# A change to a kernel

A Trainium2 kernel in raw Bass. Each change is traced through the code before it is run; then its result is given, and at the end why.

## The inputs

From the reference program:

~~~python
D_MODEL = 1024
BATCH = 1
SEQ = 256
DEPTH = 1
GDN_HEADS = 8
GDN_DK = 128
GDN_DV = 128
GDN_CONV = 4
GDN_CHUNK = 64
DIL_PATTERN = ((128, 1), (512, 4), (2048, 16))
DIL_HEADS_PER_GROUP = 4
DIL_HD = 128
DIL_BLOCK = 128
N_EXPERTS = 64
TOP_K = 8
N_GROUPS = 8
TOPK_GROUPS = 4
D_EXPERT = 256
D_SHARED = 256
ROUTE_SCALE = 2.5
MOE_TOKEN_BLOCK = 512
EPS = 1e-6
GDN_QK_W = GDN_HEADS * GDN_DK
GDN_V_W = GDN_HEADS * GDN_DV
N_DIL_GROUPS = len(DIL_PATTERN)
DIL_HEADS = N_DIL_GROUPS * DIL_HEADS_PER_GROUP
DIL_W = DIL_HEADS * DIL_HD
DIL_OUT_W = DIL_HEADS_PER_GROUP * DIL_HD
SPLIT_WIDTHS = (GDN_QK_W, GDN_QK_W, GDN_V_W, GDN_V_W, GDN_HEADS, GDN_HEADS,
                DIL_W, DIL_W, DIL_W, D_MODEL, D_MODEL)
IN_W = sum(SPLIT_WIDTHS)
SPLIT_OFFSETS = tuple(sum(SPLIT_WIDTHS[:i + 1]) for i in range(len(SPLIT_WIDTHS) - 1))
DEPTH_2 = 2
N_MIXERS = 2
N_META = 16
N_HEADS = 8
HEAD_DIM = D_MODEL // (2 * N_HEADS)
V_DIM = 2 * HEAD_DIM
CONV_WIDTH = 3
CONV_GROUPS = 8
def setup_inputs(seed=0):
    out = dict(first_inputs(seed))
    for name, value in second_inputs(seed + 1).items():
        if name != "x":
            out[name + "_2"] = value
    return out
def setup_inputs(seed=0):
    import zlib
    import numpy as np
    out = dict(_drawn_inputs(seed))
    spreads = {}
    factors = {'dil_q_norm_g': 3.562, 'dil_k_norm_g': 3.084}
    for name, (base, spread) in spreads.items():
        noise = np.random.default_rng([zlib.crc32(name.encode()), seed]).standard_normal(out[name].shape)
        drawn = base * np.exp(spread * noise) if base else spread * noise
        out[name] = __import__('jax').numpy.asarray(drawn.astype(out[name].dtype))
    for name, factor in factors.items():
        out[name] = (out[name] * factor).astype(out[name].dtype)
    return out
~~~

## The kernel

This version passes the check below. Parts that the changes do not touch are left out, as marked.

~~~python
from contextlib import ExitStack
import concourse.bass as bass
import numpy as np
from concourse import mybir
ALU = mybir.AluOpType
ACT = mybir.ActivationFunctionType
AX = mybir.AxisListType
F32 = mybir.dt.float32
F32R = mybir.dt.float32r
P = 128
D = 1024
KB = 8
T = 256
META = 16
L = T + META
NH = 8
NSLOT = 4
NG = 3
NE = 64
DFF = 4096
EPS = 1e-6
BIG = 1e30
LAM0 = 0.2
RAW = 4
SMALL = [("c", 8), ("b_ada", 48), ("g_mix", 8), ("g_ffn", 8), ("conv", 96), ("gdn_g", 1),
         ("dq_g", 1), ("dk_g", 1), ("norm2", 64), ("conv2", 24), ("subln", 1),
         ("a_log", 8), ("dt", 8), ("rbias", 64)]
LEVELS = [1, 2, 4, 8, 16, 32, 64]
CONST = {"cn": [("ident", 128), ("ones", 128), ("tri", 128), ("eps", 1)],
# ... lines 30 to 32 left out
def columns(table):
    at, out = 0, {}
    for name, n in table:
        out[name] = (at, n)
        at += n
    return out, at
# ... lines 39 to 42 left out
    def low(a, b, s):
        return (a // (2 * s) == b // (2 * s)) & (a // s % 2 == 1) & (b // s % 2 == 0)
    def dil(q, k, g):
        dist = q - k
        ok = (dist >= 0) & ((dist <= 128) if g == 0 else (dist % (4 if g == 1 else 16) == 0))
        return np.where(ok, 0.0, -BIG)
    def away(q0, nk):
        dist = (i + q0) - np.arange(nk)[None, :]
        return np.where(dist >= 0, -dist, -BIG)
# ... lines 52 to 58 left out
class Tok:
    def __init__(self, q, n):
        self.q, self.n, self.used = q, n, False
class Queue:
    def __init__(self, name, sem):
        self.name, self.sem, self.ops = name, sem, []
    def add(self, fn, waits):
        t = Tok(self, len(self.ops))
        for w in waits:
            if w is not None:
                w.used = True
        self.ops.append((fn, [w for w in waits if w is not None], t))
        return t
    def number(self):
        n = 0
        for _, _, t in self.ops:
            if t.used and t.q is self:
                n += 1
            t.value = n
    def emit(self, eng):
        seen = {}
        for fn, waits, t in self.ops:
# ... lines 81 to 92 left out
class DmaLine:
    def __init__(self, sem):
        self.sem, self.count = sem, 0
    def start(self, queue, out, in_, waits):
        self.count += 16
        t = Tok(self, self.count)
        t.value = self.count
        queue.add(lambda e: e.dma_start(out, in_).then_inc(self.sem, 16), waits)
        return t
class Buf:
    def __init__(self, ap):
        self.ap, self._free, self.held = ap, [], False
    def __getitem__(self, k):
        return self.ap[k]
    @property
    def free(self):
        return self._free
    @free.setter
    def free(self, toks):
        self._free, self.held = list(toks), False
class Ring:
    def __init__(self, aps):
        self.bufs, self.n = [Buf(a) for a in aps], 0
    def take(self):
        for _ in self.bufs:
            b = self.bufs[self.n % len(self.bufs)]
            self.n += 1
            if not b.held:
                b.held = True
                return b
        raise AssertionError("every buffer is held")
def stream_plan():
    out = [("w_ada", n) for n in range(8)]
    for p in range(4):
        for j, n in enumerate((p, 4 + p, 8 + p, 12 + p)):
            out += [("w_in", n), ("w_ada", 8 + 4 * p + j)]
    out += [("w_in", n) for n in range(34, 42)]
    out += [("w_in", 16 + n + o) for o in range(2) for n in range(0, 18, 2)]
    out += [("w_up_gdn", n) for n in range(4)] + [("w_up_dil", n) for n in range(2)] + [("w_out", n) for n in range(4)]
    for e in range(NE + 1):
        out += [("w_eg", e), ("w_eu", e)]
        if e:
            out.append(("w_ed", e - 1))
    out.append(("w_ed", NE))
    for p in range(4):
        out += [("w_in2", p), ("w_in2", 4 + p), ("w_in2", 8 + p)]
    for i in range(2):
        out += [("w_out2", 4 * i + n) for n in range(4)]
        out += [("w_up2", 16 * i + n) for n in range(16)] + [("w_down2", 16 * i + n) for n in range(16)]
        if i == 0:
            out += [("w_in2", 12 + 4 * j + p) for p in range(4) for j in range(3)]
    return out
def weave(mains, side, num, den):
    n = 0
    mains = list(mains)
    while mains:
        for g in list(mains):
            if next(g, mains) is mains:
                mains.remove(g)
                continue
            n += num
            while n >= den:
                n -= den
                next(side, None)
def drain(g):
    for _ in g:
        pass
def program(nc, ins, out):
# ... lines 161 to 163 left out
    with ctx:
        def sb(name, cols, dt=F32, scope=ctx):
            return scope.enter_context(nc.sbuf_tensor(name, [P, cols], dt))
        def sbr(name, cols, scope=ctx):
            return sb(name + "_h", cols, F32R, scope)[:, :], sb(name + "_l", cols, F32R, scope)[:, :]
        def sem(name):
            return ctx.enter_context(nc.semaphore(name))
        pe, act, dve, pool, sp = (Queue(n, sem("s_" + n)) for n in ("pe", "act", "dve", "pool", "sp"))
        psum = [ctx.enter_context(nc.psum_tensor(f"ps{i}", [P, 512], F32)) for i in range(8)]
        raw = sb("wraw", RAW * 2048)
        sm_t = sb("sm", nsm)
        cn_t = sb("cn", ncn)
        R = sb("R", KB * L)[:, :].rearrange("p (k t) -> p k t", k=KB)
        HH, HL = (a.rearrange("p (k t) -> p k t", k=KB) for a in sbr("H", KB * L))
        YR = sbr("Y", KB * L)
        wpair = [sbr(f"w{i}", 2048) for i in range(2)]
        def sm(name, a=0, n=None):
            o, w = SM[name]
            return sm_t[:, o + a:o + a + (w - a if n is None else n)]
        def cn(name, a=0, n=None):
            o, w = CN[name]
            return cn_t[:, o + a:o + a + (w - a if n is None else n)]
        ident, ones = cn("ident"), cn("ones")
        def fetch(name, scope, waits):
            table, total = columns(CONST[name])
            t_ = sb("k" + name, total, scope=scope)
            def get(n):
                o, w = table[n]
                return t_[:, o:o + w]
            get.tok = DmaLine(sem("s_" + name)).start(sp, t_[:, :], ins[name], waits)
            return get
        def fetch_all(name, cols, scope, waits):
            t_ = sb("k" + name, cols, scope=scope)[:, :]
            return t_, DmaLine(sem("s_" + name)).start(sp, t_, ins[name], waits)
        misc = [DmaLine(sem(f"s_m{i}")) for i in range(4)]
        t_sm = misc[1].start(act, sm_t[:, :], ins["small"], [])
        t_x = misc[2].start(act, R, ins["x"], [])
        t_cn = misc[0].start(act, cn_t[:, :], ins["cn"], [])
        plan = stream_plan()
        lines = [DmaLine(sem(f"s_w{i}")) for i in range(RAW)]
        raws = [Buf(raw[:, i * 2048:(i + 1) * 2048]) for i in range(RAW)]
        state = {"at": 0, "loaded": 0, "split": 0, "pairs": 0, "used": 0}
        units = {}
        def source(name, n):
            if n == NE and name in ("w_eg", "w_eu", "w_ed"):
                return ins[{"w_eg": "w_sg", "w_eu": "w_su", "w_ed": "w_sd"}[name]]
            return ins[name][n]
        class Unit:
            pass
        def f32(ap):
            return ap.bitcast(F32)
        def weights(*key):
            halve()
            n = state["at"]
            assert plan[n] == key, (plan[n], key)
            state["at"] += 1
            while state["loaded"] < min(len(plan), n + RAW):
                m = state["loaded"]
                b = raws[m % RAW]
                u = units[m] = Unit()
                u.raw, u.k = b, b.ap.rearrange("p (k n) -> p k n", k=KB)
                u.tok = lines[m % RAW].start(sp, b.ap, source(*plan[m]), b.free)
                state["loaded"] += 1
            m = state["split"]
            while m < min(len(plan), n + RAW) and n >= 7:
                if plan[m][0] != "w_ada":
                    if state["pairs"] - state["used"] == 2:
                        break
                    u = units[m]
                    i = state["pairs"] % 2
                    state["pairs"] += 1
                    u.h, u.l = wpair[i]
                    before = pair_free[i]
                    th = copy(act, u.h, u.raw.ap, [u.tok] + before)
                    u.i = i
                    rest.append((u, th, before))
                m += 1
            state["split"] = m
            return units.pop(n)
        pair_free = [[], []]
        rest = []
        def halve():
            while rest:
                u, th, before = rest.pop(0)
                u.split = tt(dve, u.l, u.raw.ap, f32(u.h), ALU.subtract, [th] + before)
                u.raw.free = [u.split]
        def used_up(u, t):
            if hasattr(u, "i"):
                pair_free[u.i] = [t]
                state["used"] += 1
            else:
                u.raw.free = [t]
        def block_of(u, k, c0, n=P, parts=KB):
            w = 2048 // parts
            return u.h[:, k * w + c0:k * w + c0 + n], u.l[:, k * w + c0:k * w + c0 + n]
        def mm(out_ap, pairs, waits, start=True, stop=True, skip=False):
            def f(e):
                n = len(pairs)
                for i, (a, b) in enumerate(pairs):
                    r = e.matmul(out_ap, a, b, start=start and i == 0, stop=stop and i == n - 1,
                                 skip_group_check=skip)
                return r
            return pe.add(f, waits)
        def mm3(out_ap, pairs, waits, start=True, stop=True, skip=False):
            ab = []
            for (ah, al), (bh, bl) in pairs:
                ab += [(ah, bh), (ah, bl), (al, bh)]
            return mm(out_ap, ab, waits, start, stop, skip)
        def two(pair, *idx):
            return pair[0][idx], pair[1][idx]
        def tr(out_ap, in_ap, waits, n=P):
            return pe.add(lambda e: e.transpose(out_ap, in_ap, cn_t[0:n, CN["ident"][0]:CN["ident"][0] + n]), waits)
        def actf(o, i, func, waits, **kw):
            return act.add(lambda e: e.activation(o, i, func, **kw), waits)
        def tt(q, o, a, b, op, waits):
            return q.add(lambda e: e.tensor_tensor(o, a, b, op), waits)
        def ts(q, o, a, s1, s2, op0, op1, waits):
            if s2 is None:
                return q.add(lambda e: e.tensor_scalar(o, a, s1, None, op0), waits)
            return q.add(lambda e: e.tensor_scalar(o, a, s1, s2, op0, op1), waits)
        def stt(o, a, s, b, op0, op1, waits):
            return dve.add(lambda e: e.scalar_tensor_tensor(out=o, in0=a, scalar=s, in1=b, op0=op0, op1=op1), waits)
        def copy(q, o, a, waits):
            if q is act:
                return actf(o, a, ACT.Copy, waits)
            return q.add(lambda e: e.tensor_copy(o, a), waits)
        def recip(o, a, waits):
            return dve.add(lambda e: e.reciprocal(o, a), waits)
        def memset(q, o, v, waits):
            return q.add(lambda e: e.memset(o, v), waits)
        def rmax(o, a, ax, waits):
            return dve.add(lambda e: e.tensor_reduce(o, a, ax, ALU.max), waits)
        banks = Ring([p[:, :] for p in psum])
        eps = cn("eps")
        s1r = Ring([sb(f"st{i}", 512)[:, :] for i in range(4)])
        def rstd(src, n, scale, waits):
            b = s1r.take()
            t1 = actf(b[:, 0:n], src, ACT.Sqrt, list(waits) + b.free + [t_cn], bias=eps, scale=scale)
            t2 = recip(b[:, 0:n], b[:, 0:n], [t1])
            return b, t1, t2
        def split(oh, ol, src, waits, low=pool):
            th = copy(act, oh, src, waits)
            return tt(low, ol, src, f32(oh), ALU.subtract, [th] + list(waits))
        sqr = Ring([sb(f"sq{i}", 512)[:, :] for i in range(3)])
        tfr = Ring([sb(f"tf{i}", 512)[:, :] for i in range(3)])
        class Stats:
            def __init__(self, n):
                self.bk, self.n, self.k = banks.take(), n, 0
            def add(self, a, tok):
                s, n, k = sqr.take(), self.n, self.k
                w = [tok] + s.free
                if k % 3 == 0:
                    t = actf(s[:, 0:n], a, ACT.Square, w)
                else:
                    t = tt(pool if k % 3 == 2 else dve, s[:, 0:n], a, a, ALU.mult, w)
                self.t = mm(self.bk[:, 0:n], [(ones, s[:, 0:n])], [t, t_cn] + self.bk.free, start=k == 0, stop=k == KB - 1)
                s.free = [self.t]
                self.k += 1
            def done(self):
                assert self.k == KB
                rs, ta, tb = rstd(self.bk[:, 0:self.n], self.n, 1.0 / D, [self.t])
                self.bk.free = [ta]
                return rs, tb
        def scaled(x, c0, rs, t_src, gcol, put, t_g=None):
            n = L - c0
            rs, tb = rs
            out_t = []
            for k in range(KB):
                f = tfr.take()
                t = stt(f[:, 0:n], x[:, k, c0:L], gcol(k), rs[:, 0:n], ALU.mult, ALU.mult, [tb, t_g, t_src[k]] + f.free)
                r, f.free = put(k, f[:, 0:n], t)
                out_t.append(r)
            rs.free = [t]
            return out_t
        def to_h(c0, rs, t_src, gcol, shift=None, t_g=None):
            def put(k, f, t):
                h, l = HH[:, k, c0:L], HL[:, k, c0:L]
                if shift is not None:
                    t = ts(dve, f, f, shift(k), None, ALU.add, None, [t])
                th = copy(act, h, f, [t])
                tl = tt(pool, l, f, f32(h), ALU.subtract, [th])
                return tl, [tl]
            return scaled(R, c0, rs, t_src, gcol, put, t_g)
        csl = sb("csl", 8)
        mod = sb("mod", 48)
        s1g = sb("s1g", 8)
        gb = sb("gb", 160)
        lm = sb("lm", 8)
        str_ = Ring([sb(f"sms{i}", 8)[:, :] for i in range(6)])
        t_cs = actf(csl[:, :], sm("c"), ACT.Silu, [t_sm])
        def ada(n, bk, at):
            w = weights("w_ada", n)
            if n < 8:
                ta = ts(dve, w.k[:, 0, :], w.k[:, 0, :], csl[:, 0:1], None, ALU.mult, None, [w.tok, t_cs])
                for k in range(1, 6):
                    ta = stt(w.k[:, k, :], w.k[:, k, :], csl[:, k:k + 1], w.k[:, k - 1, :], ALU.mult, ALU.add, [ta])
                for k in (6, 7):
                    tb = actf(w.k[:, k, :], w.k[:, k, :], ACT.Copy, [w.tok, t_cs], scale=csl[:, k:k + 1])
                for m in range(2):
                    t = mm(bk[:, at + m:at + m + 1], [(w.k[:, k, m * P:(m + 1) * P], ones[:, 0:1]) for k in (6, 7, 5)],
                           [ta, tb, t_cn] + bk.free)
            else:
                for m in range(2):
                    t = mm(bk[:, at + m:at + m + 1], [(w.k[:, k, m * P:(m + 1) * P], csl[:, k:k + 1]) for k in range(KB)],
                           [w.tok, t_cs] + bk.free)
            used_up(w, t)
            if n < 8:
                return t
            t2 = tt(dve, mod[:, 2 * n:2 * n + 2], bk[:, at:at + 2], sm("b_ada", 2 * n, 2), ALU.add, [t, t_sm])
            return t2
        st = Stats(T)
        for k in range(KB):
            st.add(R[:, k, META:L], t_x)
        rs0 = st.done()
        bk = banks.take()
        for n in range(8):
            t_mod1 = ada(n, bk, 2 * n)
        t_mod1 = tt(dve, mod[:, 0:16], bk[:, 0:16], sm("b_ada", 0, 16), ALU.add, [t_mod1, t_sm])
        bk.free = [t_mod1]
        t = ts(dve, s1g[:, :], mod[:, 8:16], 1.0, None, ALU.add, None, [t_mod1])
        t_s1g = tt(dve, s1g[:, :], s1g[:, :], sm("g_mix"), ALU.mult, [t])
        t_h = to_h(META, rs0, [t_x] * KB, lambda k: s1g[:, k:k + 1], shift=lambda k: mod[:, k:k + 1], t_g=t_s1g)
        HX = (HH[:, :, META:L], HL[:, :, META:L])
        def proj(w, m, o, waits, x=HX, tx=None, k0=0, k1=KB):
            for k in range(k0, k1):
                t = mm3(o, [(block_of(w, k, m * P), two(x, slice(None), k, slice(None)))],
                        [w.split, tx[k] if tx else None] + (list(waits) if k == 0 else []), start=k == 0, stop=k == KB - 1)
            return t
        def unit2(key, waits, x=HX, tx=None):
            w = weights(*key)
            bk = banks.take()
            for m in range(2):
                for k in (0, 4):
                    t = proj(w, m, bk[:, m * T:(m + 1) * T], bk.free if m == 0 else [], x=x, tx=tx, k0=k, k1=k + 4)
                    if (m, k) == (0, 4):
                        halve()
                    if (m, k) != (1, 4):
                        yield None
            used_up(w, t)
            yield bk, t
        sd = ExitStack()
        sg = ExitStack()
        qkvz = [Buf(sb(f"qkvz{i}", 2048, scope=sd if i < 2 else sg)[:, :].rearrange("p (b t) -> p b t", b=8)) for i in range(4)]
        GA, GB = qkvz[0].ap, qkvz[1].ap
        cg = fetch("cg", sg, [])
        conv = sm("conv").rearrange("p (b j) -> p b j", b=24)
        def project_pair(p, S):
            B = qkvz[p]
            S["B"] = B.ap
            for j in range(4):
                for r in unit2(("w_in", 4 * j + p), [], tx=t_h):
                    if r is None:
                        yield
                bk, t = r
                ys = B[:, 2 * j:2 * j + 2, :]
                if j == 3:
                    t2 = actf(ys, bk.ap.rearrange("p (m t) -> p m t", m=2), ACT.Silu, [t] + B.free)
                    bk.free = [t2]
                    S["z"] = t2
                else:
                    for m in range(2):
                        b = 8 * j + 2 * p + m
                        x = bk[:, m * T:(m + 1) * T]
                        y = B[:, 2 * j + m, :]
                        tc = ts(dve, y, x, conv[:, b, 3:4], None, ALU.mult, None, [t, t_sm] + B.free)
                        for i in range(1, 4):
                            tc = stt(y[:, i:T], x[:, 0:T - i], conv[:, b, 3 - i:4 - i], y[:, i:T], ALU.mult, ALU.add, [tc])
                    bk.free = [tc]
                    S["qkv"[j]] = actf(ys, ys, ACT.Silu, [tc])
                a = banks.take()
                a.free = [ada(8 + 4 * p + j, a, 0)]
                S["mod"] = a.free[0]
                yield
            for j in range(2):
                ys = B[:, 2 * j:2 * j + 2, :]
                s = sqr.take()
                s2 = s.ap.rearrange("p (m t) -> p m t", m=2)
                t = actf(s2, ys, ACT.Square, [S["qk"[j]]] + s.free)
                bk = banks.take()
                tm = mm(bk[:, :], [(ones, s[:, :])], [t] + bk.free)
                s.free = [tm]
                rs, ta, tb = rstd(bk[:, :], 512, 1.0, [tm])
                bk.free = [ta]
                t = stt(ys, ys, float(P) ** -0.5 if j == 0 else 1.0, rs.ap.rearrange("p (m t) -> p m t", m=2), ALU.mult, ALU.mult, [tb])
                rs.free = [t]
                S["qk"[j]] = t
# ... lines 450 to 457 left out
        YH = tuple(a[:, 0:2048].rearrange("p (h t) -> p h t", h=8) for a in YR)
        t_y = [None] * 8
        def bc4(x):
            return x.unsqueeze(1).to_broadcast([P, 4, P])
        def b4(bank):
            return bank.ap.rearrange("p (m j) -> p m j", m=4)
        def delta(p, S0):
            B = S0["B"]
            def cols(b, i):
                return B[:, b, i * P:(i + 1) * P]
# ... lines 468 to 473 left out
            for n, (m, i) in enumerate(mats):
                t_kk = mm(kk[:, n * P:(n + 1) * P], [(k_(m, i), k_(m, i))], [tk] + kk.free)
            for n, (m, i) in enumerate(mats):
                h = 2 * p + m
# ... lines 478 to 482 left out
            UO, PB, QK = A, X, D2
# ... lines 484 to 556 left out
            A.free = AT.free = M.free = X.free = [t_n, t_m, t_uo]
            def small(dst, lhs, rhs, waits, lfree, q=act):
                bu = banks.take()
                a = mm(bu[:, 0:P], [(lhs, rhs)], list(waits) + bu.free)
                c = copy(q, dst.ap, bu[:, 0:P], [a] + dst.free)
                bu.free = [c]
                for f in lfree:
                    f.free = [a]
                return a, c
# ... lines 566 to 620 left out
        def gate(first, G, tg, war):
            for u in range(4):
                for r in unit2(("w_in", first + u), [], tx=t_h):
                    if r is None:
                        yield
                bk, t = r
                c = actf(G[:, 2 * u:2 * u + 2, :], bk.ap.rearrange("p (m t) -> p m t", m=2), ACT.Sigmoid, [t] + war)
                bk.free = [c]
                tg[u] = c
                yield
# ... lines 631 to 641 left out
        bk = banks.take()
# ... lines 643 to 651 left out
        bk.free = [t2]
# ... lines 653 to 660 left out
        bk = banks.take()
# ... lines 662 to 665 left out
        bk.free = [t10]
# ... lines 667 to 670 left out
        def more_pairs():
            yield from project_pair(2, Ss[2])
            yield from project_pair(3, Ss[3])
        def both_gates():
            yield from gate(34, GA, t_ga, qkvz[0].free)
            yield from gate(38, GB, t_gb_, qkvz[1].free)
# ... lines 677 to 708 left out
        YB = tuple(a.rearrange("p (h t) -> p h t", h=4) for a in sbr("YB", 1024, se))
        sf = ExitStack()
        QD = sb("QD", 6144, scope=sf)[:, :].rearrange("p (b t) -> p b t", b=24)
        VD = sb("VD", 3072, scope=sf)[:, :].rearrange("p (t n) -> p t n", t=2)
# ... lines 713 to 804 left out
        def project_set(o):
            yield from project_dil([o, o + 2, o + 4, o + 6, o + 8, o + 10])
            yield from project_v([o, o + 2, o + 4])
# ... lines 808 to 860 left out
        CT = sb("CT", T, scope=sx)[:, :]
# ... lines 862 to 864 left out
        bk = banks.take()
# ... lines 866 to 871 left out
        bk.free = [t]
# ... lines 873 to 898 left out
        bk = banks.take()
        for i in range(2):
            t = tr(bk[0:64, i * P:(i + 1) * P], cmb[:, i, :], [t_c] + bk.free)
        t_ct = copy(dve, CT[0:64, :], bk[0:64, 0:T], [t])
        bk.free = [t_ct]
        acc = banks.bufs[0:4]
# ... lines 905 to 910 left out
        for b in acc:
            assert not b.held
        def down(e, i, ta):
            w = weights("w_ed", e)
            ah, al = arr[i]
            for j in range(KB):
                bi = j // 2
                t = mm3(acc[bi][:, (j % 2) * T:(j % 2 + 1) * T],
                        [(block_of(w, f, j * P, parts=2), (ah[:, f * T:(f + 1) * T], al[:, f * T:(f + 1) * T])) for f in range(2)],
                        [ta, w.split] + acc[bi].free, start=(e == 0 and j % 2 == 0), stop=(e == NE), skip=True)
            used_up(w, t)
            arr_free[i] = [t]
            return t
        prev = None
        for e in range(NE + 1):
            bg, bu = mb.take(), mb.take()
            w = weights("w_eg", e)
            for f in range(2):
                tg = proj(w, f, bg[:, f * T:(f + 1) * T], bg.free, tx=t_h2)
            used_up(w, tg)
            w = weights("w_eu", e)
            if e < NE:
                bc, cb = mb.take(), cbs.take()
                tcb = mm(bc[:, 0:T], [(cn_t[0:64, CN["ident"][0] + e:CN["ident"][0] + e + 1].to_broadcast([64, P]), CT[0:64, :])],
                         [t_ct] + bc.free)
                tcc = copy(act, cb[:, 0:T], bc[:, 0:T], [tcb] + cb.free)
                bc.free = [tcc]
            for f in range(2):
                tu = proj(w, f, bu[:, f * T:(f + 1) * T], bu.free, tx=t_h2)
            used_up(w, tu)
            a = afr.take()
            t1 = actf(a.ap, bg[:, :], ACT.Silu, [tg] + a.free)
            bg.free = [t1]
            if prev is not None:
                down(*prev)
            a3 = a.ap.rearrange("p (f t) -> p f t", f=2)
# ... lines 947 to 951 left out
            i = e % 2
            t3 = split(arr[i][0], arr[i][1], a.ap, [t2] + arr_free[i])
            a.free = [t3]
            prev = (e, i, t3)
        t_acc = down(*prev)
        for j in range(KB):
            t_r[j] = stt(R[:, j, META:L], acc[j // 2][:, (j % 2) * T:(j % 2 + 1) * T], mod[:, 40 + j:41 + j], R[:, j, META:L],
                         ALU.mult, ALU.add, [t_acc])
            acc[j // 2].free = [t_r[j]]
        st = Stats(L)
        for j in range(KB):
            st.add(R[:, j, :], t_r[j])
# ... lines 964 to 966 left out
        MT = sb("MT", KB * L, scope=s2)[:, :].rearrange("p (b t) -> p b t", b=KB)
        HF = (HH, HL)
        OT = tuple(a.rearrange("p (b t) -> p b t", b=KB) for a in YR)
        QT = [(0, 16), (16, 128), (144, 128)]
        def one(bk):
            return bk[:, 0:L]
        def add_mix(rs, t_src, gi, c0, st=None):
            def put(k, f, t):
                t = tt(pool, R[:, k, c0:L], R[:, k, c0:L], f, ALU.add, [t])
                if st is not None:
                    st.add(R[:, k, c0:L], t)
                return t, [t]
            return scaled(MT, c0, rs, t_src, lambda k: n2[:, gi, k:k + 1], put)
        def mixer_out(layer, tx):
            toks = []
            sm_ = Stats(L)
            for u in range(4):
                w = weights("w_out2", 4 * layer + u)
                for m in range(2):
                    bk = banks.take()
                    t = proj(w, m, one(bk), bk.free, x=OT, tx=tx)
                    c = copy(act if m else dve, MT[:, 2 * u + m, :], one(bk), [t])
                    bk.free = [c]
                    toks.append(c)
                    sm_.add(MT[:, 2 * u + m, :], c)
                used_up(w, t)
            st_ = Stats(L)
            return add_mix(sm_.done(), toks, 4 * layer + 1, 0, st_), st_
        def mlp(layer, tr_, rs, c0):
            th = to_h(0, rs, tr_, lambda k: n2[:, 4 * layer + 2, k:k + 1])
            n = L - c0
            sc_ = ExitStack()
            X2 = tuple(a.rearrange("p (b t) -> p b t", b=32) for a in sbr(f"X{layer}", 32 * L, sc_))
            toks = []
            for u in range(16):
                w = weights("w_up2", 16 * layer + u)
                for m in range(2):
                    bk = banks.take()
                    t = proj(w, m, bk[:, 0:n], bk.free, x=(HH[:, :, c0:L], HL[:, :, c0:L]), tx=th)
                    halve()
                    b = 2 * u + m
                    f = tfr.take()
                    c = actf(f[:, 0:n], bk[:, 0:n], ACT.Relu, [t] + f.free)
                    c2 = tt(dve, f[:, 0:n], f[:, 0:n], bk[:, 0:n], ALU.mult, [c])
                    bk.free = [c2]
                    c3 = split(X2[0][:, b, c0:L], X2[1][:, b, c0:L], f[:, 0:n], [c2])
                    f.free = [c3]
                    toks.append(c3)
                used_up(w, t)
            dt_ = []
            sm_ = Stats(n)
            for g in range(4):
                bks = [banks.take(), banks.take()]
                for kc in range(4):
                    w = weights("w_down2", 16 * layer + 4 * g + kc)
                    for m in range(2):
                        for k in range(KB):
                            t = mm3(bks[m][:, 0:n], [(block_of(w, k, m * P), two(X2, slice(None), 8 * kc + k, slice(c0, L)))],
                                    [w.split, toks[8 * kc + k]] + bks[m].free, start=kc == 0 and k == 0, stop=kc == 3 and k == KB - 1)
                    used_up(w, t)
                for m in range(2):
                    c = copy(act if m else dve, MT[:, 2 * g + m, c0:L], bks[m][:, 0:n], [t])
                    bks[m].free = [c]
                    dt_.append(c)
                    sm_.add(MT[:, 2 * g + m, c0:L], c)
            sc_.close()
            st_ = None if layer else Stats(L)
            return add_mix(sm_.done(), dt_, 4 * layer + 3, c0, st_), st_
        t_hh = to_h(0, st.done(), t_r, lambda k: n2[:, 0, k:k + 1])
        sa = ExitStack()
# ... lines 1037 to 1042 left out
        s.free = [t]
        t = actf(lm[:, 0:2], lm[:, 0:2], ACT.Exp, [t])
        t = tt(dve, lm[:, 2:3], lm[:, 0:1], lm[:, 1:2], ALU.subtract, [t])
        t_lam = ts(dve, lm[:, 2:3], lm[:, 2:3], LAM0, None, ALU.add, None, [t])
        t_sub = ts(dve, lm[:, 3:4], sm("subln"), 1.0 - LAM0, None, ALU.mult, None, [t_sm])
        QK2 = sb("QK2", 16 * L, scope=sa)[:, :].rearrange("p (b t) -> p b t", b=16)
        VV = sb("VV", 3072, scope=sa)[:, :].rearrange("p (t n) -> p t n", t=3)
        ps_ = Ring([sb(f"pp{i}", 544, scope=sa)[:, :].rearrange("p (c k) -> p c k", c=2) for i in range(3)])
        at_ = Ring([sb(f"at{i}", 384, scope=sa)[:, :].rearrange("p (j q) -> p j q", j=3) for i in range(2)])
        t_over = t_acc
        t_vz = memset(pool, VV[:, 0, :], 0.0, [t_over, t_r[7]])
# ... lines 1054 to 1061 left out
        def project_heads(p):
            for j in range(2):
                w = weights("w_in2", 4 * j + p)
                for m in range(2):
                    bk = banks.take()
                    for k in (0, 4):
                        t = proj(w, m, one(bk), bk.free, x=HF, tx=t_hh, k0=k, k1=k + 4)
                        if k == 0:
                            yield
                    b = 8 * j + 2 * p + m
                    c = actf(QK2[:, b, :], one(bk), ACT.Copy, [t, t_over, t3], scale=1.0 if j else 0.125)
                    bk.free = [c]
                    tqk[b] = c
                    if m == 1:
                        used_up(w, t)
                    yield
            w = weights("w_in2", 8 + p)
            for i, (q0, nq) in enumerate(QT):
                bk = banks.take()
                for k in range(KB):
                    t = mm3(bk[:, 0:256], [(two(HF, slice(None), k, slice(q0, q0 + P)), block_of(w, k, 0, 256))],
                            [w.split, t_hh[k]] + bk.free, start=k == 0, stop=k == KB - 1)
                c = copy(dve, VV[0:nq, i, p * 256:(p + 1) * 256], bk[0:nq, 0:256], [t, t_vz])
                bk.free = [c]
                if i == 2:
                    used_up(w, t)
                yield
            t_vv[p] = c
        def attend(h):
            p = h // 2
            if True:
                slope = 2.0 ** (-(h + 1))
                ob = banks.take()
                for i, (q0, nq) in enumerate(QT):
                    nk = q0 + nq
                    bc = [banks.take(), banks.take()]
                    for c in range(2):
                        t = mm(bc[c][0:nq, 0:nk], [(QK2[64 * c:64 * c + 64, h, q0:q0 + nq], QK2[64 * c:64 * c + 64, 8 + h, 0:nk])],
                               [tqk[h], tqk[8 + h]] + bc[c].free)
                    pb = ps_.take()
                    for c in range(2):
                        tb = stt(pb[0:nq, c, 0:nk], c2(f"nd{i}")[0:nq, :], slope, bc[c][0:nq, 0:nk], ALU.mult, ALU.add, [t, c2.tok] + pb.free)
                        bc[c].free = [tb]
                    sv = str_.take()
                    t = rmax(sv[0:nq, 0:2], pb[0:nq, :, 0:nk], AX.X, [tb] + sv.free)
                    t = ts(dve, sv[0:nq, 2:4], sv[0:nq, 0:2], -1.0, None, ALU.mult, None, [t])
                    for c in range(2):
                        te = actf(pb[0:nq, c, 0:nk], pb[0:nq, c, 0:nk], ACT.Exp, [t], bias=sv[0:nq, 2 + c:3 + c],
                                  accum_out=sv[0:nq, 4 + c:5 + c])
                    t = recip(sv[0:nq, 6:8], sv[0:nq, 4:6], [te])
                    t = ts(dve, sv[0:nq, 7:8], sv[0:nq, 7:8], lm[0:nq, 2:3], None, ALU.mult, None, [t, t_lam])
                    t1 = ts(dve, pb[0:nq, 1, 0:nk], pb[0:nq, 1, 0:nk], sv[0:nq, 7:8], None, ALU.mult, None, [t])
                    t1 = stt(pb[0:nq, 0, 0:nk], pb[0:nq, 0, 0:nk], sv[0:nq, 6:7], pb[0:nq, 1, 0:nk], ALU.mult, ALU.subtract, [t1])
                    sv.free = [t1]
                    yield
                    bt = banks.take()
                    for j in range(i + 1):
                        k0, n_ = QT[j]
                        tx = tr(bt[0:n_, j * P:j * P + nq], pb[0:nq, 0, k0:k0 + n_], [t1] + bt.free, n=nq)
                    at = at_.take()
                    c1 = copy(act, at[0:16, 0, 0:nq], bt[0:16, 0:nq], [tx] + at.free)
                    if i:
                        c1 = copy(act, at[:, 1:i + 1, 0:nq], bt[:, P:(i + 1) * P].rearrange("p (j q) -> p j q", j=i), [tx])
                    bt.free = [c1]
                    pb.free = [tx]
                    yield
                    t = mm(ob[:, q0:q0 + nq], [(VV[:, j, h * P:(h + 1) * P], at[:, j, 0:nq]) for j in range(i + 1)],
                           [c1, t_vv[p]] + ob.free)
                    at.free = [t]
                f = tfr.take()
                c = copy(act, f[:, 0:L], one(ob), [t] + f.free)
                ob.free = [c]
                s = sqr.take()
                d = tt(pool, s[:, 0:L], f[:, 0:L], f[:, 0:L], ALU.mult, [c] + s.free)
                yield
                bs = banks.take()
                e = mm(bs[:, 0:L], [(ones, s[:, 0:L])], [d] + bs.free)
                s.free = [e]
                rs, f1, f2 = rstd(bs[:, 0:L], L, 1.0 / P, [e])
                bs.free = [f1]
                t = stt(f[:, 0:L], f[:, 0:L], lm[:, 3:4], rs[:, 0:L], ALU.mult, ALU.mult, [f2, c, t_sub])
                rs.free = [t]
                t_ot[h] = split(OT[0][:, h, :], OT[1][:, h, :], f[:, 0:L], [t])
                f.free = [t_ot[h]]
                yield
        drain(project_heads(0))
        for p in range(4):
            side = project_heads(p + 1) if p < 3 else iter(())
            weave([attend(2 * p), attend(2 * p + 1)], side, 2, 3)
            drain(side)
        tr_, st = mixer_out(0, t_ot)
        sa.close()
        tr_, st = mlp(0, tr_, st.done(), 0)
        t_hh = to_h(0, st.done(), tr_, lambda k: n2[:, 4, k:k + 1])
        sa = ExitStack()
        BCU = sb("BCU", 24 * L, scope=sa)[:, :].rearrange("p (b t) -> p b t", b=24)
        yv = Ring([sb(f"yv{i}", L, scope=sa)[:, :] for i in range(2)])
        cv = sm("conv2").rearrange("p (b j) -> p b j", b=8)
        t_ot = [None] * KB
        for p in range(4):
            tb_ = {}
            for j in range(3):
                w = weights("w_in2", 12 + 4 * j + p)
                for m in range(2):
                    bk = banks.take()
                    t = proj(w, m, one(bk), bk.free, x=HF, tx=t_hh)
                    c = copy(act, BCU[:, 8 * j + 2 * p + m, :], one(bk), [t, tr_[7]])
                    bk.free = [c]
                    tb_[j, m] = c
                used_up(w, t)
            for m in range(2):
                k = 2 * p + m
                u_ = BCU[:, 16 + k, :]
                y_ = yv.take()
                t = tt(pool, u_, u_, BCU[:, 8 + k, :], ALU.mult, [tb_[1, m], tb_[2, m]])
                t = ts(dve, y_.ap, u_, cv[:, k, 2:3], None, ALU.mult, None, [t] + y_.free)
                for j in (1, 2):
                    t = stt(y_[:, j:L], u_[:, 0:L - j], cv[:, k, 2 - j:3 - j], y_[:, j:L], ALU.mult, ALU.add, [t])
                t = tt(pool, y_.ap, y_.ap, BCU[:, k, :], ALU.mult, [t, tb_[0, m]])
                t_ot[k] = split(OT[0][:, k, :], OT[1][:, k, :], y_.ap, [t])
                y_.free = [t_ot[k]]
        tr_, st = mixer_out(1, t_ot)
# ... lines 1184 to 1186 left out
        s2.close()
        for q in (pe, act, dve, pool, sp):
            q.number()
        block = ctx.enter_context(nc.Block())
        @block.tensor
        def _(e):
            pe.emit(e)
        @block.scalar
        def _(e):
            act.emit(e)
        @block.vector
        def _(e):
            dve.emit(e)
        @block.gpsimd
        def _(e):
            pool.emit(e)
        @block.sync
        def _(e):
            sp.emit(e)
            e.wait_ge(t_out.q.sem, t_out.value)
def tile_weights(w, cols=256):
    K, N = w.shape
    return np.ascontiguousarray(w.reshape(K // P, P, N // cols, cols).transpose(2, 1, 0, 3)).reshape(N // cols, P, -1)
def by_feature(v):
    v = np.asarray(v)
    return v.reshape(-1, P).T
def kernel(**inputs):
# ... lines 1214 to 1217 left out
    q3, z, ba, rest = wi[:, :3072], wi[:, 3072:4096], wi[:, 4096:4112], wi[:, 4112:]
# ... lines 1219 to 1242 left out
        "w_ada": tile_weights(a["w_ada"][0]),
# ... lines 1244 to 1260 left out
    ins = {k[3:]: nc.dram_tensor(k, v.shape, F32, kind="ExternalInput").ap() for k, v in arrays.items()}
    out = nc.dram_tensor("out_0", (P, KB, T), F32, kind="ExternalOutput").ap()
# ... lines 1263 to 1267 left out
~~~

## The check

Each version is built for the chip and then run in the instruction-level simulator with its race detector on. The run must end, and the outputs must be finite and agree with the reference within bounds. A version can fail by a data race, a semaphore race, a deadlock, NaN or inf, wrong values, a read of memory that it has not written, or a refusal by the build. The simulator fills memory that was never written with NaN and refuses most reads of bytes that still belong to an earlier tile. The race detector takes semaphore waits and drains, with what follows from them, as order. Queue order serves between TensorE's matmuls and transposes, except in the row-tile case below; on another engine it does not order a compute instruction's write after an earlier compute instruction's read, whatever the distance. It also counts as data races, when nothing orders them, two engines on one PSUM bank and 32-partition quadrant, reads included; two matmuls from different row tiles of one tiling mode into one bank and quadrant; and two Pool instructions in which different Q7 cores both read or both write the same 16 partitions, the cores being counted from each operand's start partition. A wait on an engine's compute instruction covers its earlier compute instructions. Most reads of SBUF or PSUM bytes last written under another tensor's name are refused, padding included.

## Change 1, to the kernel above

~~~diff
--- before.py
+++ after.py
@@ -202,7 +202,7 @@
         plan = stream_plan()
         lines = [DmaLine(sem(f"s_w{i}")) for i in range(RAW)]
         raws = [Buf(raw[:, i * 2048:(i + 1) * 2048]) for i in range(RAW)]
-        state = {"at": 0, "loaded": 0, "split": 0, "pairs": 0, "used": 0}
+        state = {"at": 0, "loaded": 0, "split": 0, "pairs": 0, "eager": False}
         units = {}
         def source(name, n):
             if n == NE and name in ("w_eg", "w_eu", "w_ed"):
@@ -213,7 +213,6 @@
         def f32(ap):
             return ap.bitcast(F32)
         def weights(*key):
-            halve()
             n = state["at"]
             assert plan[n] == key, (plan[n], key)
             state["at"] += 1
@@ -223,34 +222,51 @@
                 u = units[m] = Unit()
                 u.raw, u.k = b, b.ap.rearrange("p (k n) -> p k n", k=KB)
                 u.tok = lines[m % RAW].start(sp, b.ap, source(*plan[m]), b.free)
+                u.part, u.half = [None, None], False
                 state["loaded"] += 1
-            m = state["split"]
-            while m < min(len(plan), n + RAW) and n >= 7:
-                if plan[m][0] != "w_ada":
-                    if state["pairs"] - state["used"] == 2:
-                        break
-                    u = units[m]
+            if n >= 7:
+                split_next()
+            return units.pop(n)
+        pair_free = [[[], []], [[], []]]
+        def split_next():
+            while state["split"] < state["loaded"]:
+                if plan[state["split"]][0] != "w_ada":
+                    u = units[state["split"]]
                     i = state["pairs"] % 2
+                    free = pair_free[i]
+                    u.i, (u.h, u.l) = i, wpair[i]
+                    a, b, c = (x.rearrange("p (k m n) -> p m k n", k=KB, m=2) for x in (u.h, u.l, u.raw.ap))
+                    todo = [m for m in range(2) if u.part[m] is None and free[m] is not None]
+                    if len(todo) == 2:
+                        th = copy(act, u.h, u.raw.ap, [u.tok] + free[0] + free[1])
+                        u.part = [tt(dve, u.l, u.raw.ap, f32(u.h), ALU.subtract, [th] + free[0] + free[1])] * 2
+                    else:
+                        for m in todo:
+                            th = copy(act, a[:, m], c[:, m], [u.tok] + free[m])
+                            u.part[m] = tt(dve, b[:, m], c[:, m], f32(a[:, m]), ALU.subtract, [th] + free[m])
+                    for m in todo:
+                        free[m] = None
+                    if None in u.part:
+                        return
+                    u.split = u.part[1]
+                    u.raw.free = [u.split]
                     state["pairs"] += 1
-                    u.h, u.l = wpair[i]
-                    before = pair_free[i]
-                    th = copy(act, u.h, u.raw.ap, [u.tok] + before)
-                    u.i = i
-                    rest.append((u, th, before))
-                m += 1
-            state["split"] = m
-            return units.pop(n)
-        pair_free = [[], []]
-        rest = []
-        def halve():
-            while rest:
-                u, th, before = rest.pop(0)
-                u.split = tt(dve, u.l, u.raw.ap, f32(u.h), ALU.subtract, [th] + before)
-                u.raw.free = [u.split]
+                state["split"] += 1
+        def half_used(u, t):
+            if not state["eager"]:
+                return
+            u.half = True
+            pair_free[u.i][0] = [t]
+            split_next()
+        def used(m, u, t):
+            half_used(u, t) if m == 0 else used_up(u, t)
         def used_up(u, t):
             if hasattr(u, "i"):
-                pair_free[u.i] = [t]
-                state["used"] += 1
+                pair_free[u.i][1] = [t]
+                if not u.half:
+                    pair_free[u.i][0] = [t]
+                if state["eager"]:
+                    split_next()
             else:
                 u.raw.free = [t]
         def block_of(u, k, c0, n=P, parts=KB):
@@ -307,8 +323,14 @@
         sqr = Ring([sb(f"sq{i}", 512)[:, :] for i in range(3)])
         tfr = Ring([sb(f"tf{i}", 512)[:, :] for i in range(3)])
         class Stats:
-            def __init__(self, n):
-                self.bk, self.n, self.k = banks.take(), n, 0
+            def __init__(self, n, lag=0):
+                self.bk, self.n, self.k, self.lag = banks.take(), n, 0, lag
+                self.squares = []
+            def sum_up(self, lag):
+                while len(self.squares) > lag:
+                    k, s, t = self.squares.pop(0)
+                    self.t = mm(self.bk[:, 0:self.n], [(ones, s[:, 0:self.n])], [t, t_cn] + self.bk.free, start=k == 0, stop=k == KB - 1)
+                    s.free = [self.t]
             def add(self, a, tok):
                 s, n, k = sqr.take(), self.n, self.k
                 w = [tok] + s.free
@@ -316,11 +338,12 @@
                     t = actf(s[:, 0:n], a, ACT.Square, w)
                 else:
                     t = tt(pool if k % 3 == 2 else dve, s[:, 0:n], a, a, ALU.mult, w)
-                self.t = mm(self.bk[:, 0:n], [(ones, s[:, 0:n])], [t, t_cn] + self.bk.free, start=k == 0, stop=k == KB - 1)
-                s.free = [self.t]
+                self.squares.append((k, s, t))
+                self.sum_up(self.lag)
                 self.k += 1
             def done(self):
                 assert self.k == KB
+                self.sum_up(0)
                 rs, ta, tb = rstd(self.bk[:, 0:self.n], self.n, 1.0 / D, [self.t])
                 self.bk.free = [ta]
                 return rs, tb
@@ -387,7 +410,7 @@
         def proj(w, m, o, waits, x=HX, tx=None, k0=0, k1=KB):
             for k in range(k0, k1):
                 t = mm3(o, [(block_of(w, k, m * P), two(x, slice(None), k, slice(None)))],
-                        [w.split, tx[k] if tx else None] + (list(waits) if k == 0 else []), start=k == 0, stop=k == KB - 1)
+                        [w.part[m], tx[k] if tx else None] + (list(waits) if k == 0 else []), start=k == 0, stop=k == KB - 1)
             return t
         def unit2(key, waits, x=HX, tx=None):
             w = weights(*key)
@@ -396,7 +419,7 @@
                 for k in (0, 4):
                     t = proj(w, m, bk[:, m * T:(m + 1) * T], bk.free if m == 0 else [], x=x, tx=tx, k0=k, k1=k + 4)
                     if (m, k) == (0, 4):
-                        halve()
+                        half_used(w, t)
                     if (m, k) != (1, 4):
                         yield None
             used_up(w, t)
@@ -415,6 +438,9 @@
                     if r is None:
                         yield
                 bk, t = r
+                a = banks.take()
+                a.free = [ada(8 + 4 * p + j, a, 0)]
+                S["mod"] = a.free[0]
                 ys = B[:, 2 * j:2 * j + 2, :]
                 if j == 3:
                     t2 = actf(ys, bk.ap.rearrange("p (m t) -> p m t", m=2), ACT.Silu, [t] + B.free)
@@ -430,9 +456,6 @@
                             tc = stt(y[:, i:T], x[:, 0:T - i], conv[:, b, 3 - i:4 - i], y[:, i:T], ALU.mult, ALU.add, [tc])
                     bk.free = [tc]
                     S["qkv"[j]] = actf(ys, ys, ACT.Silu, [tc])
-                a = banks.take()
-                a.free = [ada(8 + 4 * p + j, a, 0)]
-                S["mod"] = a.free[0]
                 yield
             for j in range(2):
                 ys = B[:, 2 * j:2 * j + 2, :]
@@ -921,6 +944,7 @@
             used_up(w, t)
             arr_free[i] = [t]
             return t
+        state["eager"] = True
         prev = None
         for e in range(NE + 1):
             bg, bu = mb.take(), mb.take()
@@ -979,17 +1003,17 @@
             return scaled(MT, c0, rs, t_src, lambda k: n2[:, gi, k:k + 1], put)
         def mixer_out(layer, tx):
             toks = []
-            sm_ = Stats(L)
+            sm_ = Stats(L, 1)
             for u in range(4):
                 w = weights("w_out2", 4 * layer + u)
                 for m in range(2):
                     bk = banks.take()
                     t = proj(w, m, one(bk), bk.free, x=OT, tx=tx)
+                    used(m, w, t)
                     c = copy(act if m else dve, MT[:, 2 * u + m, :], one(bk), [t])
                     bk.free = [c]
                     toks.append(c)
                     sm_.add(MT[:, 2 * u + m, :], c)
-                used_up(w, t)
             st_ = Stats(L)
             return add_mix(sm_.done(), toks, 4 * layer + 1, 0, st_), st_
         def mlp(layer, tr_, rs, c0):
@@ -1003,7 +1027,7 @@
                 for m in range(2):
                     bk = banks.take()
                     t = proj(w, m, bk[:, 0:n], bk.free, x=(HH[:, :, c0:L], HL[:, :, c0:L]), tx=th)
-                    halve()
+                    used(m, w, t)
                     b = 2 * u + m
                     f = tfr.take()
                     c = actf(f[:, 0:n], bk[:, 0:n], ACT.Relu, [t] + f.free)
@@ -1012,9 +1036,8 @@
                     c3 = split(X2[0][:, b, c0:L], X2[1][:, b, c0:L], f[:, 0:n], [c2])
                     f.free = [c3]
                     toks.append(c3)
-                used_up(w, t)
             dt_ = []
-            sm_ = Stats(n)
+            sm_ = Stats(n, 2)
             for g in range(4):
                 bks = [banks.take(), banks.take()]
                 for kc in range(4):
@@ -1068,12 +1091,11 @@
                         t = proj(w, m, one(bk), bk.free, x=HF, tx=t_hh, k0=k, k1=k + 4)
                         if k == 0:
                             yield
+                    used(m, w, t)
                     b = 8 * j + 2 * p + m
                     c = actf(QK2[:, b, :], one(bk), ACT.Copy, [t, t_over, t3], scale=1.0 if j else 0.125)
                     bk.free = [c]
                     tqk[b] = c
-                    if m == 1:
-                        used_up(w, t)
                     yield
             w = weights("w_in2", 8 + p)
             for i, (q0, nq) in enumerate(QT):
@@ -1081,10 +1103,10 @@
                 for k in range(KB):
                     t = mm3(bk[:, 0:256], [(two(HF, slice(None), k, slice(q0, q0 + P)), block_of(w, k, 0, 256))],
                             [w.split, t_hh[k]] + bk.free, start=k == 0, stop=k == KB - 1)
+                if i == 2:
+                    used_up(w, t)
                 c = copy(dve, VV[0:nq, i, p * 256:(p + 1) * 256], bk[0:nq, 0:256], [t, t_vz])
                 bk.free = [c]
-                if i == 2:
-                    used_up(w, t)
                 yield
             t_vv[p] = c
         def attend(h):
@@ -1144,11 +1166,13 @@
                 t_ot[h] = split(OT[0][:, h, :], OT[1][:, h, :], f[:, 0:L], [t])
                 f.free = [t_ot[h]]
                 yield
+        state["eager"] = False
         drain(project_heads(0))
         for p in range(4):
             side = project_heads(p + 1) if p < 3 else iter(())
             weave([attend(2 * p), attend(2 * p + 1)], side, 2, 3)
             drain(side)
+        state["eager"] = True
         tr_, st = mixer_out(0, t_ot)
         sa.close()
         tr_, st = mlp(0, tr_, st.done(), 0)
@@ -1165,10 +1189,10 @@
                 for m in range(2):
                     bk = banks.take()
                     t = proj(w, m, one(bk), bk.free, x=HF, tx=t_hh)
+                    used(m, w, t)
                     c = copy(act, BCU[:, 8 * j + 2 * p + m, :], one(bk), [t, tr_[7]])
                     bk.free = [c]
                     tb_[j, m] = c
-                used_up(w, t)
             for m in range(2):
                 k = 2 * p + m
                 u_ = BCU[:, 16 + k, :]
~~~

### Trace

1. The hunks, in order.
- `state`: `used` is dropped and `eager` added.
- `weights`: no `halve()`; each unit gets `u.part`, `u.half`; splitting moves to `split_next()`. Touches `raws` (4 slots), `wpair` (2 pairs), `pair_free` per half.
- `half_used`, `used`, `used_up`: release of pair halves.
- `Stats`: `lag`, queue `squares`; touches `sqr` (3 buffers) and one bank.
- `proj`: waits on `w.part[m]`. `unit2`: `half_used` replaces `halve`.
- `project_pair`: `ada` is moved ahead of the convolution; bank `a` is taken while `bk` is held.
- `eager` is set True before the expert loop, False before `project_heads(0)`, True before `mixer_out(0)`.
- `mixer_out`, `mlp`, `project_heads`, conv mixer: earlier releases; lags 1 and 2.

2. Is every unit fully split when `weights` returns it? At n=7, loaded = 11. Units 8 and 10 are `w_in`, 9 is `w_ada`. `pair_free` starts as `[[], []]` twice, and `[]` is not None, so unit 8 takes pair 0 and unit 10 pair 1 in the full-width branch. Both `free` lists become None. At n=8, unit 11 is `w_ada` and is skipped. At n=9, unit 12 is loaded and wants pair 0. `unit2` has already run `used_up(w, t)` on unit 8, which sets `[1]` and, as `u.half` is False, `[0]`. Unit 12 is split. The printed consumers release one unit before asking for the next, so on a run without `w_ada` units n-1 and n hold the pairs, and while `eager` is False `weights(n)` splits n+1 into n-1's pair. No returned unit other than those of `w_ada` has None in `part`. `project_dil`, `project_v` and `up_gdn` are left out; the old limit of two live pairs is the same as the new one there.

3. Can the eager path mix halves? In `mlp`, unit n holds pair A and n+1 pair B, both split. After m=0, `half_used` sets `pair_free[A][0] = [t]`. `split_next` points to n+2, which is loaded (loaded = n+4). `todo = [0]`, part 0 is split, `free[0] = None`, and `None in u.part` returns without advancing `pairs`. After m=1, `used_up` sets `[1]`; `u.half` is True so `[0]` stays None. Re-entry gives `todo = [1]`, part 1 is split, and `pairs` and `split` advance. `weights(n+1)` finds n+2 done. Half 1 is never freed before half 0, so part 1's subtract is queued no earlier than part 0's.

4. Does the half copy overwrite columns still being read? `"p (k m n) -> p m k n"` with k=8, m=2 gives n=128: half m is columns k*256 + m*128 to +127. `block_of(w, k, m * P)` at `parts=KB` reads exactly those. The m=1 matmuls in flight read the other columns. `half_used` is reached with effect only from `mixer_out`, `mlp` up and the conv mixer, all with that layout. `w_ed` uses `parts=2`, but it is released whole by `used_up` and waits on `w.split`.

5. Is `u.split = u.part[1]` enough where part 0 was separate? Both are Vector compute instructions and part 0 is the earlier; by the check's rule a wait on an engine's compute instruction covers its earlier compute instructions. Each subtract waits for its `th`, so the ScalarE writes of `u.h` are covered too. Closed for `w_ed`, `w_down2` and `w_in2` 8+p.

6. Write-after-read on `wpair`. The ScalarE copy into `u.h` must follow the matmuls and the earlier Vector read `f32(u.h)`. It waits on `free[m]`, the last matmul of that half, and that matmul's group waited on `part[m]`, the Vector read of the same columns. The subtract into `u.l` waits on `th` and the same `free[m]`. In-order matmul completion, which the Trainium skill's TensorE page states, makes the last matmul's token enough.

7. Write-after-read on `raws`. `weights(n)` loads n+3 into the slot of n-1. Its `b.free` is `[u.split]`, set when n-1 was fully split, before it was returned. That subtract follows both `th` reads through its own waits and part 0's. For `w_ada`, `hasattr(u, "i")` is False since `split_next` skips it, and `used_up` puts `[t]` on the raw buffer. Closed.

8. The switch of `eager`. At the expert loop's first use no half is outstanding; a `used_up` with `u.half` False frees both halves. On False, `half_used` returns before setting `u.half`, so `project_heads` frees both halves at m=1; no unit is live at a switch. After the last unit the loop condition `split < loaded` ends the function.

9. `Stats` with lag. Lag 2: before `add`, up to two squares are pending, each holding an `sqr` buffer. `add` takes the third, appends it, and `sum_up(2)` pops the oldest and frees it. Three buffers suffice, and the printed `mlp` and `mixer_out` take no other `sqr` before `done`. Trips: k=0 and 1 emit nothing, k=2 emits the matmul for 0 with `start`, k=7 emits 5; `done` emits 6 and 7, the last with `stop`. `self.t` is then that of k=7. `sm_.done()` is evaluated before `add_mix` begins to add to `st_`. The bank stays held until `done`, so interleaved `proj` groups lie in other banks, and a `start` clears only its own bank's bits, as the Trainium skill's PSUM page says. Closed.

10. `project_pair`: does holding `bk` and `a` together break something? `a` is another bank because `bk` is held; `a.free` is set with no yield between. `ada` is legal there, as the `w_in` unit is released and the plan places `w_ada` next. The convolution still waits on `t`. One more bank is needed for a moment while `delta` generators may hold some; part of `delta` is left out, so the count cannot be formed. Eight banks against a transient need of two leaves six.

11. Can a wait be circular? Every wait list holds tokens already created, DMA tokens included, so the order of creation is an order for all queues. The delayed matmuls also wait only on older tokens. No deadlock is seen. The moved `used_up` in `project_heads` only makes a release earlier, with the same `t`.

12. Operand legality. The half copies are `[P, 8, 128]` in SBUF, step 1 innermost, partitions from dim 0, fp32 to float32r as for the full copy. `bitcast` keeps 4 bytes per element. Both Vector inputs start at partition 0. No tensor is added, so space is unchanged. All printed calls of `halve` and uses of `used` are gone.

13. Weighing. The riskiest access is the ScalarE copy into half 0 of a pair while m=1 matmuls read the other half; `[u.tok] + free[m]` and the (k m n) column split close it. Remaining doubt lies in the bank count during `delta` and in unseen consumers. The forecast is a pass.

Verdict before the run: it passes the check (chance of passing: 87 in 100).

### Result

The version passed the check.

## Why change 1 passed

A near version failed with a data race:

~~~text
RaceCondition: Single-core race (core 0)
WRITE(w1_h) without proper synchronization with prior op READ(w1_h) which is PE instruction #1428, but this WRITE is only synchronized with PE instructions through #1422.
Prior Instruction I-1624 :  PE Matmult out=[dt.float32@ps3_set:[[512, 128], [1, 256]]] in=[dt.float32r@H_l_set+16:[[2176, 128], [1, 256]], dt.float32r@w1_h_set:[[2048, 128], [1, 128]]] start_tensor_calc=False stop_tensor_calc=False tile_size=(128, 128) tile_position=(0, 0) 
[cut]
~~~

From that version to this one (the hunks that bear on the fault; 7 others are left out):

~~~diff
--- before.py
+++ after.py
@@ -203,5 +203,5 @@
         lines = [DmaLine(sem(f"s_w{i}")) for i in range(RAW)]
         raws = [Buf(raw[:, i * 2048:(i + 1) * 2048]) for i in range(RAW)]
-        state = {"at": 0, "loaded": 0, "split": 0, "pairs": 0}
+        state = {"at": 0, "loaded": 0, "split": 0, "pairs": 0, "eager": False}
         units = {}
         def source(name, n):
@@ -223,5 +223,5 @@
                 u.raw, u.k = b, b.ap.rearrange("p (k n) -> p k n", k=KB)
                 u.tok = lines[m % RAW].start(sp, b.ap, source(*plan[m]), b.free)
-                u.part = [None, None]
+                u.part, u.half = [None, None], False
                 state["loaded"] += 1
             if n >= 7:
@@ -254,4 +254,7 @@
                 state["split"] += 1
         def half_used(u, t):
+            if not state["eager"]:
+                return
+            u.half = True
             pair_free[u.i][0] = [t]
             split_next()
@@ -260,6 +263,9 @@
         def used_up(u, t):
             if hasattr(u, "i"):
-                pair_free[u.i] = [[t], [t]] if pair_free[u.i][0] is None else [pair_free[u.i][0], [t]]
-                split_next()
+                pair_free[u.i][1] = [t]
+                if not u.half:
+                    pair_free[u.i][0] = [t]
+                if state["eager"]:
+                    split_next()
             else:
                 u.raw.free = [t]
~~~

The easiest place to break is a pair whose half 0 is released early and at once refilled. `split_next` then sets `free[0]` to None. The later `used_up` must not offer half 0 again for the old matmul: `if not u.half:` keeps None there. In the early `unit2` phases `if not state["eager"]: return` removes early release altogether.

The near version had `[[t], [t]] if pair_free[u.i][0] is None`. By the code, that revives half 0. `split_next` then takes only half 1, because `u.part[0]` is set, and leaves `free[0]` holding an old token while the new unit owns the pair. When a later unit wants that pair, half 0 can be copied with that stale token as the copy's only wait on TensorE.

The message fits: a WRITE to `w1_h`, synchronized with PE only through #1422, against #1428, which reads `w1_h` at offset 0, 128 columns, with `H_l+16`: block k=0 of half 0. A token from that unit's own half release would have covered this read. The part of the message shown does not name the writing instruction; in the printed code only ScalarE's copies write `u.h`.

The deciding rule is the check's: a write needs a wait that covers another engine's earlier reads of the same bytes. Here the tokens in `free` supply it, through `[u.tok] + free[0] + free[1]` for a whole unit and `[u.tok] + free[m]` for a half, as long as no entry is stale.

On a chip. No chip run of this version is shown, and a pass in the simulator leaves that open.

The trace in hindsight. The forecast was right. Step 3 decided it: "`u.half` is True so `[0]` stays None", the very state the near version lost; steps 4 and 6 close the column split and the wait. Step 10 rested on left-out parts of `delta`, and step 2 on unseen `project_dil`, `project_v` and `up_gdn`; the pass settles, for the simulator, that banks sufficed and those consumers fit. The trace did not name `unit2` when it dealt with `eager`, but step 4 covers it: `half_used` has effect only from `mixer_out`, `mlp` and the conv mixer.

To carry over. When a buffer's release is divided into parts that can be refilled at once, check that the final release does not mark free again a part whose new owner has already taken it.
